# A change to a kernel

A Trainium2 kernel in Tile. Each change is traced through the code before it is run; then its result is given, and at the end why.

## The inputs

From the reference program:

~~~python
D_MODEL = 2048
BATCH = 1
SEQ = 256
DEPTH = 1
MEM_LEN = 256
RMS_EPS = 1e-6
MLSTM_HEADS = 4
MLSTM_WIDTH = D_MODEL // 2
MLSTM_V_DIM = MLSTM_WIDTH // MLSTM_HEADS
MLSTM_QK_DIM = MLSTM_V_DIM // 2
MLSTM_QK_WIDTH = MLSTM_HEADS * MLSTM_QK_DIM
MLSTM_CHUNK = 64
GATE_SOFTCAP = 15.0
RWKV_WIDTH = D_MODEL // 2
RWKV_HEAD = 64
RWKV_HEADS = RWKV_WIDTH // RWKV_HEAD
RWKV_DECAY_RANK = 64
RWKV_A_RANK = 64
RWKV_GATE_RANK = 160
RWKV_GN_EPS = 64e-5
MLSTM_COLS = (MLSTM_QK_WIDTH, MLSTM_QK_WIDTH, MLSTM_WIDTH, MLSTM_WIDTH, MLSTM_HEADS, MLSTM_HEADS)
RWKV_COLS = (RWKV_WIDTH, RWKV_WIDTH, RWKV_WIDTH, RWKV_DECAY_RANK, RWKV_A_RANK, RWKV_GATE_RANK)
MLSTM_TOTAL = sum(MLSTM_COLS)
RWKV_TOTAL = sum(RWKV_COLS)
GATE_TOTAL = 2 * D_MODEL
IN_COLS = MLSTM_TOTAL + RWKV_TOTAL + GATE_TOTAL
XATTN_HEADS = 4
XATTN_HEAD_DIM = 128
XATTN_WIDTH = XATTN_HEADS * XATTN_HEAD_DIM
D_FF = 4 * D_MODEL
CONV_WIDTH = 3
kernel_name = "hybrid_mlstm_rwkv7_gated_xattn_convffn"
~~~

The reference program's inputs, by name, type and shape:

~~~text
x: float32 [1, 256, 2048]
mem: float32 [1, 256, 2048]
mix_pre_norm: float32 [1, 2048]
w_in: float32 [1, 2048, 10536]
mlstm_b_i: float32 [1, 4]
mlstm_b_f: float32 [1, 4]
mlstm_head_norm: float32 [1, 1024]
rwkv_mu: float32 [1, 3360]
rwkv_w0: float32 [1, 1024]
rwkv_w_up: float32 [1, 64, 1024]
rwkv_a0: float32 [1, 1024]
rwkv_a_up: float32 [1, 64, 1024]
rwkv_g_up: float32 [1, 160, 1024]
rwkv_k_k: float32 [1, 1024]
rwkv_k_a: float32 [1, 1024]
rwkv_r_k: float32 [1, 16, 64]
rwkv_ln_g: float32 [1, 1024]
rwkv_ln_b: float32 [1, 1024]
w_branch_a: float32 [1, 1024, 2048]
w_branch_b: float32 [1, 1024, 2048]
w_mix_out: float32 [1, 2048, 2048]
mix_post_norm: float32 [1, 2048]
xattn_pre_norm: float32 [1, 2048]
mem_norm: float32 [1, 2048]
xattn_wq: float32 [1, 2048, 512]
xattn_wkv: float32 [1, 2048, 1024]
xattn_wo: float32 [1, 512, 2048]
xattn_post_norm: float32 [1, 2048]
ffn_pre_norm: float32 [1, 2048]
ffn_w_up: float32 [1, 2048, 16384]
ffn_conv_w: float32 [1, 3, 16384]
ffn_conv_b: float32 [1, 16384]
ffn_w_down: float32 [1, 8192, 2048]
ffn_post_norm: float32 [1, 2048]
~~~

## The kernel

This version passes the check below. Parts that the changes do not touch are left out, as marked.

~~~python
import math
from contextlib import ExitStack
import numpy as np
import concourse.bass as bass
import concourse.tile as tile
from concourse import mybir
F32 = mybir.dt.float32
F32R = mybir.dt.float32r
AF = mybir.ActivationFunctionType
ALU = mybir.AluOpType
AX = mybir.AxisListType
P = 128
D = 2048
S = 256
KD = D // P
EPS = 1e-6
GN_EPS = 64e-5
# ... lines 18 to 40 left out
        self.eng, self.fixed, self.per, self.spent = eng, fixed, per, 0.0
# ... lines 42 to 52 left out
class Spread:
# ... lines 54 to 56 left out
        self.bulk, self.back, self.chains = [], [], []
# ... lines 58 to 71 left out
    def add(self, gen, chain=0, phase=0, back=False, ahead_of=None):
        s = {"gen": gen, "done": False, "gap": chain, "next": self.tick + phase}
        if ahead_of in self.back:
            self.back.insert(self.back.index(ahead_of), s)
        else:
            (self.chains if chain else self.back if back else self.bulk).append(s)
        return s
# ... lines 79 to 96 left out
        for _ in range(n):
# ... lines 98 to 101 left out
    def need(self, s):
        while s and not s["done"]:
            if s in self.bulk:
                self._piece(self.bulk[0])
            elif s in self.back:
                self._piece(self.back[0])
            else:
                self._piece(s)
# ... lines 110 to 113 left out
def _layer(ctx, tc, nc, d, dbg):
    act, dve = Meter(nc.scalar, 200.0, 0.83), Meter(nc.vector, 70.0, 1.04)
    pool, pe, sp = nc.gpsimd, nc.tensor, nc.sync
    side = Spread(act, dve)
    cp = ctx.enter_context(tc.tile_pool(name="cp", bufs=1))
# ... lines 119 to 121 left out
    def U(name, shape=None, dt=F32):
        return mp.tile(shape or [P, 8, S], dt, tag="U", bufs=7, name=name)
    def T2(name, shape=None, dt=F32):
        return mp.tile(shape or [P, 2, S], dt, tag="T2", bufs=6, name=name)
# ... lines 126 to 129 left out
    def C(name, tag, shape=None, dt=F32):
        return mp.tile(shape or [P, S], dt, tag=tag, bufs=1, name=name)
    def small(name, shape, bufs=2):
        return mp.tile(shape, F32, tag="sm_" + name, bufs=bufs, name=name)
    def acc(name, shape=None):
        return pp.tile(shape or [P, 512], F32, tag="acc", bufs=4, name=name)
    def aux(name, shape=None):
        return pp.tile(shape or [P, 512], F32, tag="aux", bufs=4, name=name)
    def mm(out, lhsT, rhs, start=True, stop=True):
        pe.matmul(out, lhsT, rhs, start=start, stop=stop, skip_group_check=True)
    def keep_warm(n):
        q = aux("warm", [P, P])
        for _ in range(n):
# ... lines 143 to 150 left out
    def pcol(n, i=0, w=1):
        return par[:, PC[n] + i:PC[n] + i + w]
    def ccol(n, w, o=0):
        return con[:, CC[n] + o:CC[n] + o + w]
    ident = ccol("id", 128)
    E2 = [slice(0, 64), slice(64, 128)]
# ... lines 157 to 174 left out
    def rstd_of(out, ss, n, eps=EPS):
        v = small("var", [P, 8])[:, 0:out.shape[1]]
        dve.tensor_scalar(v, ss, 1.0 / n, eps, op0=ALU.mult, op1=ALU.add)
        pool.tensor_tensor(out, v, mhalf[:, 0:out.shape[1]], op=ALU.pow)
# ... lines 179 to 184 left out
    def split_gain(hi, lo, src, g):
        act.activation(hi, src, AF.Identity, scale=g)
        dve.scalar_tensor_tensor(lo, src, g, hi, op0=ALU.mult, op1=ALU.subtract)
    def bc(ap, n):
        return ap.unsqueeze(1).broadcast_to((ap.shape[0], n, ap.shape[1]))
    class Stat:
# ... lines 191 to 199 left out
        def add(self, src):
            if self.n == 0:
                self.start()
                act.activation(self.acc, src, AF.Square)
            else:
                q = self.square()
                act.activation(q, src, AF.Square)
                dve.tensor_add(self.acc, self.acc, q)
            self.n += 1
        def fold(self):
            dve.tensor_add(self.acc[:, 0], self.acc[:, 0], self.acc[:, 1])
        def last(self, src, tag, meanwhile):
            self.fold()
            sq = C("sql", tag, [P, 2, S])
# ... lines 214 to 249 left out
    def block(kind, srcs, xs, evac, before=None, cols=512, pool_=None, pre=None, bankwise=False, tail=0):
        blocks.append(dict(kind=kind, srcs=srcs, xs=xs, evac=evac, before=before, cols=cols,
                           pool=pool_ or acc, pre=pre, task=None, bankwise=bankwise, tail=tail))
# ... lines 253 to 473 left out
    M, tasks = {}, {}
# ... lines 475 to 509 left out
    def sm_rest(wa, gl0, gl1):
# ... lines 511 to 520 left out
        for i, (name, bias) in enumerate((("lw", "w0"), ("at", "a0"))):
            o = M[name] = U(name)
            for p4 in range(2):
                qs = [aux("zwa", [P, 2, S]) for _ in range(2)]
# ... lines 525 to 544 left out
    def gates():
# ... lines 546 to 605 left out
        for _ in range(4):
# ... lines 607 to 615 left out
        pw = U("pw", [P, 4, 384])
# ... lines 617 to 619 left out
        for _ in range(4):
            yield
        for h2 in range(2):
# ... lines 623 to 627 left out
            for j in range(2):
                h = h2 * 2 + j
                for (jt, dq), ci in CI.items():
                    o = jt * 256 + dq * 64 - jt * 128
                    dve.tensor_scalar(pw[:, h, o:o + 64], q[:, j, dq * 64:(dq + 1) * 64], cols[:, ci, h:h + 1], 0.0,
                                      op0=ALU.subtract, op1=ALU.max)
                yield
        for h in range(4):
            act.activation(pw[:, h], pw[:, h], AF.Exp, scale=-1.0)
        for o in (0, 256):
            for e in range(2):
                v = pw[E2[e], :, o + e * 64:o + e * 64 + 64]
                pool.tensor_mul(v, v, bc(ccol("im", 64)[E2[e]], 4))
            pool.memset(pw[E2[1], :, o:o + 64], 0.0)
        yield
    pce = cp.tile([P, 8, 4], F32, name="pce")
    def r_evac(hf):
        def gen(ps):
            if hf == 0:
                M["rr"] = U("rr")
            for g in range(2):
                pr = PR()
                dve.tensor_mul(pr, ps[g], bc(st0.rb, 2))
# ... lines 651 to 656 left out
    def k_evac(hf):
        def gen(ps):
            if hf == 0:
                M["KR"] = big("KR", [P, 8, 4, 2, 64])
                M["BK"] = big("BK", [P, 8, 4, 2, 64])
            kr = M["BK"].rearrange("p a c s t -> p a (c s t)")
            for g in range(2):
                pr = PR()
                dve.tensor_mul(pr, ps[g], bc(st0.rb, 2))
# ... lines 666 to 670 left out
            for g in range(2):
                tasks["k"] = side.add(k_group(hf * 4 + g * 2), back=True)
            if hf == 1:
                tasks["inv"] = side.add(inverses(), back=True)
        return gen
    def k_group(p0):
        yield from side.patience(tasks["smr"], 60)
        KR, BK, at, lw, rr = M["KR"], M["BK"], M["at"], M["lw"], M["rr"]
        ss = slice(p0, p0 + 2)
        yield from side.patience(tasks["gates"], 60)
        if p0 == 0:
            tables("natural_log_exp_and_others")
        if p0 % 4:
            kt = U("kt", [P, 4, 2, S])
            k2, kk, nr, ep = (kt[:, i] for i in range(4))
        else:
            kt = [C("kt", f"au{i}", [P, 2, 2, S]) for i in range(2)]
            k2, kk, nr, ep = (kt[i // 2][:, i % 2] for i in range(4))
        kr = BK.rearrange("p a c s t -> p a (c s t)")[:, ss, 0:S]
        f8 = lambda v: v.rearrange("p a (c t) -> p (a c) t", c=4)
        KR8, BK8 = (v[:, ss].rearrange("p a c s t -> p (a c) s t") for v in (KR, BK))
        cum = lw[:, ss]
        for j in range(2):
            dve.tensor_tensor_scan(cum[:, j], seg, cum[:, j], 0.0, op0=ALU.mult, op1=ALU.add)
        for j in range(2):
            act.activation(kk[:, j], kr[:, j], AF.Identity, scale=pcol("kk", p0 + j))
        act.activation(nr, kk, AF.Square)
        q = yield from head_sums("ssk", nr)
        dve.tensor_scalar(nr, q, 1e-24, None, op0=ALU.max)
        act.activation(ep, cum, AF.Exp, scale=DECAY)
        yield
        act.activation(nr, nr, AF.Ln)
        act.activation(nr, nr, AF.Exp, scale=-0.5)
        yield
        for j in range(2):
            act.activation(k2[:, j], at[:, p0 + j], AF.Identity, scale=pcol("ka", p0 + j), bias=oka[:, p0 + j:p0 + j + 1])
        dve.tensor_mul(kk, kk, nr)
        pool.tensor_mul(KR8[:, :, 1], f8(rr[:, ss]), f8(ep))
        dve.scalar_tensor_tensor(KR8[:, :, 0, 1:64], f8(kk)[:, :, 1:64], -1.0, f8(ep)[:, :, 0:63],
                                 op0=ALU.mult, op1=ALU.mult)
        pool.tensor_scalar(KR8[:, :, 0, 0], f8(kk)[:, :, 0], -1.0, None, op0=ALU.mult)
        pool.tensor_copy(pce[:, ss], ep.rearrange("p a (c t) -> p a c t", c=4)[:, :, :, 63])
        pool.tensor_mul(k2, kr, k2)
        yield
        act.activation(nr, cum, AF.Exp, scale=-DECAY)
        dve.tensor_mul(kk, kk, at[:, ss])
        yield
        for e in range(2):
            dve.tensor_mul(BK8[E2[e], :, e], f8(kk)[E2[e]], f8(nr)[E2[e]])
            pool.tensor_mul(BK8[E2[e], :, 1 - e], f8(k2)[E2[e]], f8(nr)[E2[e]])
        yield
        for j in range(2):
            dve.scalar_tensor_tensor(rr[:, p0 + j], rr[:, p0 + j], pcol("rk", p0 + j), k2[:, j], op0=ALU.mult, op1=ALU.mult)
        yield
    def head_sums(name, v):
        h, l = T2("hsh", dt=F32R), T2("hsl", dt=F32R)
        yield
        split(h, l, v)
        for _ in range(3):
            yield
        q = aux(name, [P, 2, S])
        for j in range(2):
            mm(q[:, j], bones, h[:, j], stop=False)
            mm(q[:, j], bones, l[:, j], start=False)
        return q
    def inverses():
        yield from side.patience(tasks["k"], 60)
        KR, BK = M["KR"], M["BK"]
        flat = lambda v: v.rearrange("p a b -> p (a b)")
        L = C("L", "au0", [P, 32, 32])
        pool.memset(L, 0.0)
        pool.memset(flat(L)[:, 0:1024:33], 1.0)
        comp = C("comp", "bg0", [P, 32, 32])
        for hc in range(4):
            hf, c0 = hc // 2, hc % 2 * 2
            q = aux("gramA", [P, 2, 4, 64])
            for ci in range(2):
                for j in range(4):
                    for e in range(2):
                        p = hf * 4 + j
                        mm(q[E2[e], ci, j], KR[E2[e], p, c0 + ci, 0], BK[E2[e], p, c0 + ci, e])
            o = comp[:, :, hc * 8:hc * 8 + 8].rearrange("p s u -> p u s")
            v = q.rearrange("p a j s -> p (a j) s")
            dve.tensor_scalar(o, v[:, :, 0:32], ccol("bd", 1), None, op0=ALU.mult)
            dve.scalar_tensor_tensor(o, v[:, :, 32:64], ccol("bd", 1, 32), o, op0=ALU.mult, op1=ALU.add)
            yield
        A = C("A", "au1", [P, 32, 32])
        dve.transpose(flat(A), flat(comp))
        yield
        tmp = C("tmp", "bg0", [P, 1024])
        for j in range(31):
            n = j + 1, 31 - j
            o = tmp[:, 0:n[0] * n[1]].rearrange("p (r i) -> p r i", r=n[0])
            dve.tensor_tensor(o, L[:, 0:j + 1, j].unsqueeze(2).broadcast_to((P,) + n),
                              A[:, j, j + 1:32].unsqueeze(1).broadcast_to((P,) + n), op=ALU.mult)
            dve.tensor_add(L[:, 0:j + 1, j + 1:32], L[:, 0:j + 1, j + 1:32], o)
            if j % 2:
                yield
        M["cmt"] = U("cmt", [P, 2, 32, 32])
        dve.transpose(flat(M["cmt"][:, 0]), flat(L))
        Lt = C("Lt", "au1", [P, 32, 32])
        act.copy(Lt, L.rearrange("p c i -> p i c"))
        yield
        dve.transpose(flat(M["cmt"][:, 1]), flat(Lt))
        M["inv"] = True
# ... lines 776 to 784 stand in the diff
                M["vT"], M["vt"] = U("vT"), U("vt", [P, 2, 1024])
            for g in range(2):
                p0 = hf * 4 + g * 2
                pr = PR()
                dve.tensor_mul(pr, ps[g], bc(st0.rb, 2))
                yield
                for j in range(2):
                    shiftmix(M["vT"][:, p0 + j], pr[:, j], 16 + p0 + j)
                yield
            for _ in range(4):
                yield
            for t in range(2):
                q = aux("vt", [P, 4, 128])
                for j in range(4):
                    pe.transpose(q[:, j], M["vT"][:, hf * 4 + j, t * P:(t + 1) * P], ident)
                act.copy(M["vt"][:, t, hf * 512:(hf + 1) * 512], q)
                yield
            M["v", hf] = True
            start_rwkv()
            tasks["bon", hf] = side.add(bonus(hf), back=True, ahead_of=tasks["inv"])
        return gen
    def bonus(hf):
        yield from side.patience(tasks["k"], 60)
        M["bv"] = M["vT"]
        for g in range(2):
            p0 = hf * 4 + g * 2
            q = yield from head_sums("bon", M["rr"][:, p0:p0 + 2])
# ... lines 812 to 944 stand in the diff
                yield from side.patience(tasks["k"], 12)
                M["qk"] = U("qk")
            qk = M["qk"]
            for g in range(2):
                o = qk[:, i * 4 + g * 2:i * 4 + g * 2 + 2]
                if i == 0:
                    dve.tensor_mul(o, ps[g], bc(st0.rb, 2))
                else:
                    dve.scalar_tensor_tensor(o, ps[g], 128 ** -0.5, bc(st0.rb, 2), op0=ALU.mult, op1=ALU.mult)
# ... lines 954 to 965 stand in the diff
        def gen(ps):
            if n == 0:
                M["vm"] = U("vm", [P, 2, 1024])
            for t in range(2):
                act.activation(M["vm"][:, t, n * 512:(n + 1) * 512], ps[t], AF.Copy, scale=st0.rc[:, t:t + 1])
            yield
        return gen
    def o_evac(n):
        def gen(ps):
            if n == 0:
                side.need(tasks["bon", 1])
                M["so"] = U("so", [P, 2, 1024])
            for t in range(2):
                act.activation(M["so"][:, t, n * 512:(n + 1) * 512], ps[t], AF.Sigmoid, scale=st0.rc[:, t:t + 1])
            yield
            if n == 1:
                yield from mlstm()
        return gen
    def mlstm():
        pw, vm, so = M["pw"], M["vm"], M["so"]
        M["pws"] = T2("pws")
        pool.tensor_add(M["pws"].rearrange("p a b -> p (a b)").rearrange("p (h q) -> p h q", h=4),
                        pw[:, :, 128:256], pw[:, :, 256:384])
        for t in range(2):
            js = [0] if t == 0 else [0, 1]
            qd = aux("den", [P, 4])
            pws = pw[:, :, 0:128]
            if t:
# ... lines 994 to 1044 stand in the diff
        split(gs[:, 0], gs[:, 1], gl0)
        act.copy(g3[0:32], gl1[0:32])
        dve.tensor_sub(g3[32:64], gl1[0:32], g3[0:32])
        act.copy(g3[64:96], gl1[0:32])
        yield
        yield
        for p2 in range(4):
            if p2 % 2 == 0:
                w = gup[p2 // 2]
                wh, wl = C("gwh", "bg0", [P, 2, 512], F32R), C("gwl", "bg1", [P, 512], F32R)
                split(wh[:, 0], wl, w[:, 0])
                act.copy(wh[0:32, 1], w[0:32, 1])
                dve.tensor_sub(wh[64:96, 1], w[0:32, 1], wh[0:32, 1])
                act.copy(wh[32:64, 1], w[0:32, 1])
                for _ in range(4):
                    yield
            s2 = slice(p2 * 2, p2 * 2 + 2)
            q = aux("zg", [P, 2, S])
            for j in range(2):
                c = slice(p2 % 2 * 256 + j * P, p2 % 2 * 256 + j * P + P)
                mm(q[:, j], wh[:, 0, c], gs[:, 0], stop=False)
# ... lines 1066 to 1072 stand in the diff
        def gen(ps):
            sg = [T2("sg") for _ in range(2)]
            M["sg", i, cb] = sg
            for g in range(2):
                dve.tensor_mul(sg[g], ps[g], bc(st0.rb, 2))
                act.activation(sg[g], sg[g], AF.Sigmoid)
                yield
        return gen
    def br_evac(i, cb):
        def gen(ps):
            sg = M["sg", i, cb]
            if cb == 0 and i == 0:
                M["pa"] = [U("pa0"), U("pa1")]
            if cb == 0 and i == 1:
                M["mg"] = [big("mgh", dt=F32R), big("mgl", dt=F32R)]
            for g in range(2):
                s2 = slice(cb * 4 + g * 2, cb * 4 + g * 2 + 2)
# ... lines 1090 to 1092 left out
                else:
                    dve.tensor_mul(sg[g], ps[g], sg[g])
                    dve.tensor_add(sg[g], sg[g], pa)
                    split(M["mg"][0][:, s2], M["mg"][1][:, s2], sg[g])
                yield
        return gen
    def y_evac(b, st, key, gname):
        def gen(ps):
            if b == 0:
                M[key] = [U("z0"), U("z1")]
            z = M[key][b // 2]
            last = [ps[1][:, 0], xo3["apart"]] if b == 3 and key == "z2" else []
            def carry(g, js=(0, 1)):
                for j in js:
                    m = (b % 2) * 4 + g * 2 + j
                    act.activation(z[:, m], last[j] if g and last else ps[g][:, j], AF.Copy, scale=pcol(gname, b * 4 + g * 2 + j))
# ... lines 1109 to 1120 left out
            if b == 3:
                yield from st.column_of_sums()
        return gen
    def part(v, k2):
        return v[k2 // 4][:, (k2 % 4) * 2:(k2 % 4) * 2 + 2]
    class Residual:
        def __init__(self, st, key, st2, hi, lo, gname, early):
# ... lines 1128 to 1130 left out
            self.task = side.add(self.run(), chain=2 if early else 0)
        def run(self):
            st, key, hi, lo, gname = self.a
            z, xr = M[key], M["xr"]
            for _ in range(10):
# ... lines 1136 to 1145 left out
            def parts(i, js=(0, 1)):
                for j in js:
                    k = i * 2 + j
                    act.activation(hi[:, k], part(xr, i)[:, j], AF.Identity, scale=pcol(gname, k))
                for j in js:
                    k = i * 2 + j
                    dve.scalar_tensor_tensor(lo[:, k], part(xr, i)[:, j], pcol(gname, k), hi[:, k],
                                             op0=ALU.mult, op1=ALU.subtract)
                self.ready = i + 1
            def scale(i):
                dve.tensor_mul(part(z, i), part(z, i), bc(rb, 2))
            def add(i):
                dve.tensor_add(part(xr, i), part(xr, i), part(z, i))
# ... lines 1159 to 1164 left out
            if self.early:
                scale(1)
                parts(0)
            else:
                parts(0)
                scale(1)
            yield
            for i in range(1, 8):
                if i == 1:
                    add(1)
                if i < 7:
                    scale(i + 1)
                    add(i + 1)
                parts(i)
                if i == 1 and not self.early:
                    side.more()
                if self.early:
                    self.st2.add(part(xr, i - 1))
                elif i == 6:
                    self.stats = side.add(self.squares(), chain=1)
                yield
            if self.early:
                self.st2.add(part(xr, 7))
                self.stats = side.add(self.st2.column_of_sums(1), chain=1)
        def squares(self):
# ... lines 1190 to 1192 left out
            for _ in range(2):
                yield
            yield from self.st2.finish(2)
        def wait(self, n):
            for _ in range(n):
# ... lines 1198 to 1200 left out
            side.need(self.task)
            side.need(self.stats)
# ... lines 1203 to 1207 left out
    for hf in range(2):
        block("fm", W("w_in", hf), xs0, r_evac(hf), pre=pre_r0 if hf == 0 else None)
    for hf in range(2):
        block("fm", W("w_in", 2 + hf), xs0, k_evac(hf))
    for hf in range(2):
        block("fm", W("w_in", 4 + hf), xs0, v_evac(hf))
    def drain_bulk():
        while side.bulk:
            side._piece(side.bulk[0])
    block("fm", W("w_in", 6), xs0, q_evac(0))
    block("fm", W("w_in", 7), xs0, q_evac(1), )
    for n in range(2):
        block("tm", W("w_in", 8 + n), xs0, vm_evac(n))
# ... lines 1221 to 1228 stand in the diff
    def mem_prep():
        M["mh"], M["ml"] = hT("mh"), hT("ml")
        ts = []
        for c in range(10):
            if c % 2 == 0 and c < 8:
                ts.append(C("mem", f"bg{c // 2 % 2}", [P, 4, S]))
                sp.dma_start(ts[c // 2], d["mem"][:, c * 2:c * 2 + 4])
            if c >= 2:
                t = ts[c // 2 - 1][:, c % 2 * 2:c % 2 * 2 + 2]
                for j in range(2):
                    k = c * 2 - 4 + j
                    split_gain(M["mh"][:, k], M["ml"][:, k], t[:, j], pcol("mg", k))
                stm.add(t)
            yield
        yield from stm.finish()
    def start_mem():
        tasks["mem"] = side.add(mem_prep(), chain=3)
    def gated(i, cb, before):
        xs = lambda k: (M[("ha", "hb")[i]][0][:, k], M[("ha", "hb")[i]][1][:, k])
        return block("fm", W("w_br", i * 4 + cb), xs, br_evac(i, cb), before=before)
    AHEAD = 2
    for i in range(2):
        for cb in range(4 + AHEAD):
            if cb >= AHEAD:
                before = None
                if cb == AHEAD:
                    before = need_hb if i else lambda: side.need(o1["task"])
# ... lines 1256 to 1259 left out
    def load_x():
        M["xr"] = [U("xr0"), U("xr1")]
        for i in range(2):
            sp.dma_start(M["xr"][i], d["x"][:, i * 8:i * 8 + 8])
    def mo_xs(k):
        if k == 12:
            side.need(br["task"])
# ... lines 1267 to 1272 left out
    def start_res1():
        side.need(tasks["mem"])
# ... lines 1275 to 1277 left out
    def kx_evac(ps):
        M["kT"] = [T2("kT") for _ in range(2)]
        for g in range(2):
            dve.tensor_mul(M["kT"][g], ps[g], bc(stm.rb, 2))
        yield
    def qx_evac(ps):
        M["qT"] = [T2("qT") for _ in range(2)]
        for g in range(2):
            act.copy(M["qT"][g], ps[g])
        tasks["sm"] = side.add(stagger([softmax(h) for h in range(4)]), chain=1)
        yield
    def vx_evac(ps):
        xv = C("xv", "bg0", [P, 2, 512])
        M["xv"] = [xv[:, t] for t in range(2)]
        for g in range(2):
            for t in range(2):
                act.activation(M["xv"][t][:, g * S:(g + 1) * S], ps[g][:, t], AF.Copy, scale=stm.rc[:, t:t + 1])
        yield
    def stagger(gens):
        live, left = [], list(gens)
        live.append(left.pop(0))
        next(live[0])
        yield
        yield from M["res"].wait(4)
        while live or left:
            if left:
                live.append(left.pop(0))
# ... lines 1305 to 1310 left out
    def softmax(h):
        qT, kT = M["qT"], M["kT"]
        q = aux("xsc", [P, 2, S])
        for t in range(2):
            mm(q[:, t], qT[h // 2][:, h % 2, t * P:(t + 1) * P], kT[h // 2][:, h % 2])
        mx = small("mx", [P, 2], bufs=4)
        dve.tensor_reduce(mx, q, axis=AX.X, op=ALU.max)
        yield
        if h == 0:
            yield from M["res"].wait(4)
            M["spr"] = C("spr", "bg1", [P, 2, 2, S])
            M["sx"] = small("sx", [P, 2, 2], bufs=1)
            for i, sc in enumerate((128 ** -0.5, -128 ** -0.5)):
                dve.tensor_scalar(M["sx"][:, i], stx.rc, sc, None, op0=ALU.mult)
# ... lines 1325 to 1327 left out
        ps_ = small("psum", [P, 2])
        for t in range(2):
            act.activation(pr[:, t], q[:, t], AF.Exp, scale=sx[:, 0, t:t + 1], bias=mx[:, t:t + 1], accum_out=ps_[:, t:t + 1])
        dve.reciprocal(ps_, ps_)
        for t in range(2):
            dve.tensor_scalar(pr[:, t], pr[:, t], ps_[:, t:t + 1], None, op0=ALU.mult)
        yield
        q = aux("xpT", [P, 2, S])
        for t in range(2):
            for mt in range(2):
                pe.transpose(q[:, mt, t * P:(t + 1) * P], pr[:, t, mt * P:(mt + 1) * P], ident)
        if h % 2 == 0:
            M["pTs", h // 2] = C("pT", f"au{h // 2}", [P, 2, 2, S])
        M["pT", h] = M["pTs", h // 2][:, h % 2]
        act.copy(M["pT", h], q)
        yield
    def xo():
        M["oT"] = U("oT", [P, 2, 4, S], F32R)
        for h2 in range(2):
            q = aux("xo", [P, 2, S])
            for j in range(2):
                h = h2 * 2 + j
                for mt in range(2):
                    mm(q[:, j], M["xv"][mt][:, h * P:(h + 1) * P], M["pT", h][:, mt], start=(mt == 0), stop=(mt == 1))
            split(M["oT"][:, 0, h2 * 2:h2 * 2 + 2], M["oT"][:, 1, h2 * 2:h2 * 2 + 2], q)
# ... lines 1353 to 1357 left out
    def need_o():
        side.need(tasks["sm"])
        side.need(xv["task"])
        side.need(side.add(xo()))
# ... lines 1362 to 1365 left out
    def start_ffn():
        M["cv"] = C("cv", "ysb0", [P, 4, P])
        act.dma_start(M["cv"], d["conv"])
        side.need(xo3["task"])
# ... lines 1370 to 1376 left out
    def fu_evac(b):
        def gen(ps):
            us = [C("us", f"bg{g}", [P, 2, S]) for g in range(2)]
            tt = [[C("tg", f"m{j}") for j in range(2)], [C("tu", f"mt{j}") for j in range(2)]]
# ... lines 1381 to 1393 left out
            if b == 0:
                yield from M["res"].wait(30)
# ... lines 1396 to 1449 left out
    def x_tokens():
        M["xt"] = []
        for f in range(4):
            if f % 2 == 0:
                M["xt"].append(U("xt", [P, 2, 1024]))
            for t in range(2):
                q = aux("xt", [P, 4, P])
                for j in range(4):
                    k = f * 4 + j
                    pe.transpose(q[:, j], M["xr"][k // 8][:, k % 8, t * P:(t + 1) * P], ident)
                act.copy(M["xt"][f // 2][:, t, f % 2 * 512:f % 2 * 512 + 512], q.rearrange("p a b -> p (a b)"))
                yield
    def load_gain():
        M["gain"] = mp.tile([P, D], F32, tag="hT", bufs=2, name="gain")
        sp.dma_start(M["gain"], d["fpg"].partition_broadcast(P))
    def fd_evac(n):
        def gen(ps):
            if n:
                z = mp.tile([P, 2, 1024], F32, tag="hT", bufs=2, name="z3")
            else:
                z = U("z3", [P, 2, 1024])
            M["z3", n] = z
            if n == 0:
                M["ssq"], M["rco"] = small("ssq", [P, 2, 4], bufs=1), small("rco", [P, 2], bufs=1)
            ssq, rco = M["ssq"], M["rco"]
            def squares(g):
                jk = T2("jk", [P, 512])
                act.activation(jk, ps[g], AF.Square, accum_out=ssq[:, g // 2, n * 2 + g % 2:n * 2 + g % 2 + 1])
            def gain(g):
                c = slice(g % 2 * 512, g % 2 * 512 + 512)
                dve.tensor_mul(z[:, g // 2, c], ps[g], M["gain"][:, n * 1024 + c.start:n * 1024 + c.stop])
            def finish(t):
                ss = small("sso", [P, 1], bufs=2)
                dve.tensor_reduce(ss, ssq[:, t], axis=AX.X, op=ALU.add)
                rstd_of(rco[:, t:t + 1], ss, D)
            def result(t, c):
                f = slice(c % 2 * 512, c % 2 * 512 + 512)
                x, z_ = M["xt"][c // 2][:, t, f], M["z3", c // 2][:, t, f]
                if t and c == 1:
                    act.activation(z_, z_, AF.Copy, scale=rco[:, t:t + 1])
                    pool.tensor_add(x, x, z_)
                else:
                    dve.scalar_tensor_tensor(x, z_, rco[:, t:t + 1], x, op0=ALU.mult, op1=ALU.add)
                (act if t and c != 1 else sp).dma_start(d["out"][t, :, c * 512:c * 512 + 512], x)
# ... lines 1494 to 1517 left out
    for n in range(2):
        block("tm", W("w_fd", n), ax(n), fd_evac(n), cols=1024, pool_=acc if n else aux,
# ... lines 1520 to 1526 left out
def _ptile(v):
    return np.ascontiguousarray(v.reshape(-1, P).T)
def constants():
# ... lines 1530 to 1533 left out
    con[:, CC["sm"]:CC["sm"] + 64] = (i % 64)[:, None] < j[None]
    con[:, CC["im"]:CC["im"] + 64] = (i % 64)[:, None] <= j[None]
    con[:, CC["bd"]:CC["bd"] + 64] = (i % 64)[:, None] // 32 == j[None] // 32
    return con
def prepare(i):
# ... lines 1539 to 1553 left out
    put("hn", _ptile(f["mlstm_head_norm"][0]))
# ... lines 1555 to 1561 left out
    put("lng", _ptile(f["rwkv_ln_g"][0]))
    put("lnb", _ptile(f["rwkv_ln_b"][0]))
# ... lines 1564 to 1575 left out
    o["a_up"] = f["rwkv_a_up"][0]
    o["g_up"] = f["rwkv_g_up"][0]
    o["w_br"] = np.concatenate([_blocks(f["w_branch_a"][0], 512), _blocks(f["w_branch_b"][0], 512)], 0)
    o["w_mo"] = _blocks(f["w_mix_out"][0], 512)
    kv = f["xattn_wkv"][0]
    o["w_xk"], o["w_xv"] = _blocks(kv[:, :512], 512), _blocks(kv[:, 512:], 512)
    o["w_xq"] = _blocks(f["xattn_wq"][0], 512)
    o["w_xo"] = _blocks(f["xattn_wo"][0], 512)
    fu = f["ffn_w_up"][0].reshape(D, 2, 32, 256).transpose(0, 2, 1, 3).reshape(D, 2 * DFF)
    o["w_fu"] = _blocks(fu, 512)
    o["w_fd"] = _blocks(f["ffn_w_down"][0], 1024)
    return o
def kernel(**inputs):
# ... lines 1589 to 1595 stand in the diff
    with tile.TileContext(nc) as tc:
        layer(tc, d)
    r = run_bass_kernel_spmd(nc, [arrays], core_ids=[0])
    return np.asarray(r.results[0]["out_0_dram"]).reshape(1, S, D)
~~~

## The check

Each version is built for the chip and then run in the instruction-level simulator with its race detector on. The run must end, and the outputs must be finite and agree with the reference within bounds. A version can fail by a data race, a semaphore race, a deadlock, NaN or inf, wrong values, a read of memory that it has not written, or a refusal by the build. The simulator fills memory that was never written with NaN and refuses most reads of bytes that still belong to an earlier tile. Tile gives a tile its slot at its first write; tiles of one tag take their slots in the order in which the code first writes them, while other ready work may be reordered; a deadlock over slots is found when the kernel is built. The race detector takes semaphore waits and drains, with what follows from them, as order. Queue order serves between TensorE's matmuls and transposes, except in the row-tile case below; on another engine it does not order a compute instruction's write after an earlier compute instruction's read, whatever the distance. It also counts as data races, when nothing orders them, two engines on one PSUM bank and 32-partition quadrant, reads included; two matmuls from different row tiles of one tiling mode into one bank and quadrant; and two Pool instructions in which different Q7 cores both read or both write the same 16 partitions, the cores being counted from each operand's start partition. A wait on an engine's compute instruction covers its earlier compute instructions. Most reads of SBUF or PSUM bytes last written under another tensor's name are refused, padding included.

## Change 1, to the kernel above

~~~diff
--- before.py
+++ after.py
@@ -776,9 +776,8 @@
         start_rwkv()
         yield
     def start_rwkv():
-        for hf in range(2):
-            if M.get("inv") and ("v", hf) in M and hf not in tasks:
-                tasks[hf] = side.add(rwkv(hf), chain=3, phase=4 + hf)
+        if M.get("inv") and ("v", 0) in M and ("v", 1) in M and "r" not in tasks:
+            tasks["r"] = side.add(rwkv(), chain=GAP, phase=4)
     def v_evac(hf):
         def gen(ps):
             if hf == 0:
@@ -812,133 +811,193 @@
             dve.tensor_mul(M["bv"][:, p0:p0 + 2], q, M["vT"][:, p0:p0 + 2])
             yield
     T = [cp.tile([P, 4, 64], F32, name=f"T{hf}") for hf in range(2)]
-    def rwkv(hf):
-        KR, BK = M["KR"], M["BK"]
+    GAP = 4
+    def rwkv():
+        KR, BK, vt, cmt = M["KR"], M["BK"], M["vt"], M["cmt"]
         sm, im = ccol("sm", 64), ccol("im", 64)
-        p0 = hf * 4
         flat = lambda ap: ap.rearrange("p a t -> p (a t)")
         bd = bc(ccol("bd", 64), 4).rearrange("p j (b s) -> p j b s", b=2)
-        def heads():
+        H = range(2)
+        heads = [(hf, j, e) for hf in H for j in range(4) for e in H]
+        bg = [C("bg", f"bg{hf}", [P, 2, 512]) for hf in H]
+        bkt = [bg[hf][:, 0].rearrange("p (j t) -> p j t", j=4) for hf in H]
+        gx = [C("gx", f"gx{hf}", [P, 512]) for hf in H]
+        gr = [[v.rearrange("p (e j t) -> p e j t", e=2, j=4) for v in (bg[hf][:, 1], gx[hf])] for hf in H]
+        au = [C("au", f"au{hf}", [P, 2, 2, 4, 64]) for hf in H]
+        ab, uv = [v[:, 0] for v in au], [v[:, 1] for v in au]
+        m = [C("m", f"m{hf}", [P, 2, 4, 32]) for hf in H]
+        mt = [C("mt", f"mt{hf}", [P, 4, 64]) for hf in H]
+        ysb = [None, None]
+        def gram(c, hf):
+            qs = [aux("gram", [P, 4, 128]) for _ in H]
             for j in range(4):
-                for e in range(2):
-                    yield j, e
-        ysb = None
+                for e in H:
+                    mm(qs[e][:, j], flat(BK[E2[e], hf * 4 + j, c]), flat(KR[E2[e], hf * 4 + j, c]))
+            def evac():
+                for e in H:
+                    dve.tensor_mul(ab[hf][:, e], qs[e][:, :, 0:64], bc(sm, 4))
+                    dve.tensor_mul(gr[hf][c % 2][:, e], qs[e][:, :, 64:128], bc(im, 4))
+            return evac
+        def turn(q, c, hf, js):
+            for j in js:
+                pe.transpose(q[:, j - js[0]], flat(BK[:, hf * 4 + j, c]), ident)
+        def inverse(c, hf, k):
+            return cmt[:, k, :, hf * 16 + c * 4:hf * 16 + c * 4 + 4].rearrange("p s j -> p j s")
+        def diagonal(c):
+            for hf in H:
+                dve.tensor_scalar(m[hf][:, 0], inverse(c, hf, 0), ccol("bd", 1), None, op0=ALU.mult)
+        def transposed(c):
+            for hf in H:
+                dve.tensor_mul(mt[hf].rearrange("p j (b s) -> p j b s", b=2),
+                               inverse(c, hf, 1).unsqueeze(2).broadcast_to((P, 4, 2, 32)), bd)
+        def values(c):
+            for hf in H:
+                v = vt[E2[c % 2], c // 2, hf * 512:(hf + 1) * 512].rearrange("p (j e v) -> p e j v", j=4, e=2)
+                for e in H:
+                    act.copy(uv[hf][E2[1 - e], e], v[:, e])
+        def level1(c, more):
+            q = aux("lv1", [P, 512])
+            v = q[:, 0:256].rearrange("p (h j s) -> p h j s", h=2, j=4)
+            if more:
+                turn(q[:, 256:512].rearrange("p (j t) -> p j t", j=2), c, 1, (0, 1))
+            for hf, j, e in heads:
+                mm(v[E2[e], hf, j], ab[hf][E2[e], e, j], m[hf][E2[e], 0, j])
+            def evac():
+                for hf in H:
+                    act.copy(m[hf][:, 1], v[:, hf])
+                if more:
+                    act.copy(flat(bkt[1][:, 0:2]), q[:, 256:512])
+            return evac
+        evs = [gram(0, hf) for hf in H]
+        for ev in evs:
+            ev()
+        yield
+        diagonal(0)
+        transposed(0)
+        values(0)
+        yield
+        level1(0, True)()
+        yield
         for c in range(4):
+            more = c < 3
             if c % 2 == 0:
-                ysb = C(f"ysb{hf}", f"ysb{hf}", [P, 8, 64])
-            bg = C("bg", f"bg{hf}", [P, 2, 512])
-            bkt = bg[:, 0].rearrange("p (j t) -> p j t", j=4)
-            gr = bg[:, 1].rearrange("p (e j t) -> p e j t", e=2, j=4)
-            if c < 3:
-                q = aux("bkt", [P, 4, 128])
-                for j in range(4):
-                    pe.transpose(q[:, j], flat(BK[:, p0 + j, c]), ident)
-                act.copy(bkt, q)
-            au = C("au", f"au{hf}", [P, 2, 2, 4, 64])
-            ab, uv = au[:, 0], au[:, 1]
-            qs = [aux("gram", [P, 4, 128]) for _ in range(2)]
-            for j, e in heads():
-                mm(qs[e][:, j], flat(BK[E2[e], p0 + j, c]), flat(KR[E2[e], p0 + j, c]))
-            for e in range(2):
-                dve.tensor_mul(ab[:, e], qs[e][:, :, 0:64], bc(sm, 4))
-                dve.tensor_mul(gr[:, e], qs[e][:, :, 64:128], bc(im, 4))
-                yield
-            m, mt = C("m", f"m{hf}", [P, 2, 4, 32]), C("mt", f"mt{hf}", [P, 4, 64])
-            m, t1 = m[:, 0], m[:, 1]
-            inv = [M["cmt"][:, k, :, hf * 16 + c * 4:hf * 16 + c * 4 + 4].rearrange("p s j -> p j s") for k in range(2)]
-            dve.tensor_scalar(m, inv[0], ccol("bd", 1), None, op0=ALU.mult)
-            dve.tensor_mul(mt.rearrange("p j (b s) -> p j b s", b=2), inv[1].unsqueeze(2).broadcast_to((P, 4, 2, 32)), bd)
-            v = M["vt"][E2[c % 2], c // 2, hf * 512:(hf + 1) * 512].rearrange("p (j e v) -> p e j v", j=4, e=2)
-            for e in range(2):
-                act.copy(uv[E2[1 - e], e], v[:, e])
-            yield
-            q = aux("lv1", [P, 4, 32])
-            for j, e in heads():
-                mm(q[E2[e], j], ab[E2[e], e, j], m[E2[e], j])
-            act.copy(t1, q)
-            q = aux("X", [P, 4, 64])
-            for j, e in heads():
-                mm(q[E2[e], j], ab[E2[1 - e], e, j], uv[E2[1 - e], e, j])
-            for e in range(2):
-                act.copy(uv[E2[e], e], q[E2[e]])
+                ysb = [C(f"ysb{hf}", f"ysb{hf}", [P, 8, 64]) for hf in H]
+            q = aux("lv2", [P, 512])
+            v = q[:, 0:256].rearrange("p (h j s) -> p h j s", h=2, j=4)
+            ev = []
+            if more:
+                turn(q[:, 256:512].rearrange("p (j t) -> p j t", j=2), c, 1, (2, 3))
+                ev.append(gram(c + 1, 0))
+            for hf, j, e in heads:
+                mm(v[e * 64:e * 64 + 32, hf, j], m[hf][E2[e], 1, j], mt[hf][E2[e], j, 32:64])
+            x = aux("X", [P, 2, 4, 64])
+            for hf, j, e in heads:
+                mm(x[E2[e], hf, j], ab[hf][E2[1 - e], e, j], uv[hf][E2[1 - e], e, j], start=(hf == 0 and j == 0),
+                   stop=(c == 0))
             if c:
-                q = aux("X0", [P, 4, 64])
-                for j, e in heads():
-                    mm(q[E2[e], j], KR[E2[e], p0 + j, c, 0], T[hf][E2[e], j])
-                for e in range(2):
-                    dve.tensor_add(uv[E2[e], e], uv[E2[e], e], q[E2[e]])
-            yield
-            q = aux("lv2", [P, 4, 32])
-            for j, e in heads():
-                mm(q[e * 64:e * 64 + 32, j], t1[E2[e], j], mt[E2[e], j, 32:64])
-            for e in range(2):
-                r = slice(e * 64, e * 64 + 32)
-                dve.tensor_copy(mt[r, :, 32:64], q[r])
-            yield
-            q = aux("U", [P, 4, 64])
-            for j, e in heads():
-                mm(q[E2[e], j], mt[E2[e], j], uv[E2[e], e, j])
-            act.copy(uv[E2[0], 0], q[E2[0]])
-            dve.tensor_copy(uv[E2[1], 1], q[E2[1]])
-            yield
-            if c < 3:
-                q2 = aux("Tn", [P, 4, 64])
-                for j, e in heads():
-                    mm(q2[E2[e], j], bkt[:, j, e * 64:e * 64 + 64], uv[:, e, j])
+                for hf, j, e in heads:
+                    mm(x[E2[e], hf, j], KR[E2[e], hf * 4 + j, c, 0], T[hf][E2[e], j], start=False)
+            for hf in H:
+                for e in H:
+                    r = slice(e * 64, e * 64 + 32)
+                    dve.tensor_copy(mt[hf][r, :, 32:64], v[r, hf])
+                    act.copy(uv[hf][E2[e], e], x[E2[e], hf])
+            if more:
+                act.copy(flat(bkt[1][:, 2:4]), q[:, 256:512])
+            for f in ev:
+                f()
+            yield
+            if more:
+                diagonal(c + 1)
+            yield
+            if c == 2:
+                yield from turned(0, ysb_done)
+                yield
+            q = aux("U", [P, 2, 4, 64])
+            ev = []
+            if more:
+                qb = aux("bkt", [P, 4, 128])
+                turn(qb, c, 0, (0, 1, 2, 3))
+                ev.append(gram(c + 1, 1))
+            for hf, j, e in heads:
+                mm(q[E2[e], hf, j], mt[hf][E2[e], j], uv[hf][E2[e], e, j])
+            for hf in H:
+                act.copy(uv[hf][E2[0], 0], q[E2[0], hf])
+                dve.tensor_copy(uv[hf][E2[1], 1], q[E2[1], hf])
+            if more:
+                act.copy(bkt[0], qb)
+            for f in ev:
+                f()
+            yield
+            if more:
+                transposed(c + 1)
+            yield
+            if more:
+                q = aux("Tn", [P, 2, 4, 64])
+                for hf, j, e in heads:
+                    mm(q[E2[e], hf, j], bkt[hf][:, j, e * 64:e * 64 + 64], uv[hf][:, e, j])
+            qy = aux("Y", [P, 2, 4, 64])
+            for hf, j, e in heads:
+                mm(qy[E2[e], hf, j], gr[hf][c % 2][:, e, j], uv[hf][:, e, j], start=(hf == 0 and j == 0), stop=(c == 0))
+            if c:
+                for hf, j, e in heads:
+                    mm(qy[E2[e], hf, j], KR[E2[e], hf * 4 + j, c, 1], T[hf][E2[e], j], start=False)
+            f = level1(c + 1, c + 1 < 3) if more else None
+            if more:
+                for hf in H:
+                    pcb = pce[:, hf * 4:hf * 4 + 4, c].unsqueeze(2).broadcast_to((P, 4, 64))
+                    if c:
+                        dve.tensor_add(T[hf], T[hf], q[:, hf])
+                        dve.tensor_mul(T[hf], T[hf], pcb)
+                    else:
+                        dve.tensor_mul(T[hf], q[:, hf], pcb)
             cr = E2[c % 2]
-            ye = ysb.rearrange("p (a b) v -> p b a v", b=2)
-            qy = [aux("Y", [P, 4, 64]) for _ in range(2)]
-            for j, e in heads():
-                mm(qy[e][cr, j], gr[:, e, j], uv[:, e, j], start=(j == 0), stop=(c == 0))
-            if c:
-                for j, e in heads():
-                    mm(qy[e][cr, j], KR[E2[e], p0 + j, c, 1], T[hf][E2[e], j], start=False)
-            for e in range(2):
-                act.copy(ye[cr, e], qy[e][cr])
-            if c < 3:
-                pcb = pce[:, p0:p0 + 4, c].unsqueeze(2).broadcast_to((P, 4, 64))
-                if c:
-                    dve.tensor_add(T[hf], T[hf], q2)
-                    dve.tensor_mul(T[hf], T[hf], pcb)
-                else:
-                    dve.tensor_mul(T[hf], q2, pcb)
-            yield
-            if c % 2 == 0:
-                continue
-            if c == 1:
-                side.need(tasks["bon", hf])
-                bv = M["bv"]
-            tt = c // 2
-            y = ysb
+            for hf in H:
+                ye = ysb[hf].rearrange("p (a b) v -> p b a v", b=2)
+                for e in H:
+                    act.copy(ye[cr, e], qy[E2[e], hf])
+            if f:
+                f()
+            yield
+            if more:
+                values(c + 1)
+            yield
+            if c % 2:
+                ysb_done = ysb
+                yield from norm(ysb, [gr[hf][1].rearrange("p e j t -> p (e j) t") for hf in H])
+        yield from turned(1, ysb)
+        tasks["hb"] = side.add(hb_split(), back=True)
+    def norm(ysb, sqs):
+        for hf, y in enumerate(ysb):
             mean = small("gm", [P, 8])
             dve.tensor_reduce(mean, y, axis=AX.X, op=ALU.add)
             dve.tensor_scalar(mean, mean, -1.0 / 64, None, op0=ALU.mult)
             dve.tensor_add(y, y, mean.unsqueeze(2).broadcast_to((P, 8, 64)))
-            yield
-            bg = C("bg", f"bg{hf}", [P, 2, 512])
-            sq = bg[:, 0].rearrange("p (a b) -> p a b", a=8)
-            act.activation(sq, y, AF.Square)
+            act.activation(sqs[hf], y, AF.Square)
+            yield
+        rs = []
+        for hf in range(2):
             var = small("gv", [P, 8])
-            dve.tensor_reduce(var, sq, axis=AX.X, op=ALU.add)
-            r = small("gr", [P, 8])
-            rstd_of(r, var, 64, GN_EPS)
-            yield
-            dve.tensor_mul(y, y, r.unsqueeze(2).broadcast_to((P, 8, 64)))
-            yield
-            yield
-            q = aux("yT", [P, 4, 128])
+            dve.tensor_reduce(var, sqs[hf], axis=AX.X, op=ALU.add)
+            rs.append(small("gr", [P, 8]))
+            rstd_of(rs[hf], var, 64, GN_EPS)
+        yield
+        for hf, y in enumerate(ysb):
+            dve.tensor_mul(y, y, rs[hf].unsqueeze(2).broadcast_to((P, 8, 64)))
+        yield
+    def turned(tt, ysb):
+        for hf in range(2):
+            side.need(tasks["bon", hf])
+        qs = [aux("yT", [P, 4, 128]) for _ in range(2)]
+        for hf, y in enumerate(ysb):
             for j in range(4):
-                pe.transpose(q[:, j], y[:, j * 2:j * 2 + 2].rearrange("p a b -> p (a b)"), ident)
-            z = bg[:, 1].rearrange("p (j t) -> p j t", j=4)
+                pe.transpose(qs[hf][:, j], y[:, j * 2:j * 2 + 2].rearrange("p a b -> p (a b)"), ident)
+        for hf in range(2):
             for j in range(4):
-                act.activation(z[:, j], q[:, j], AF.Identity, scale=pcol("lng", p0 + j), bias=pcol("lnb", p0 + j))
-            yield
-            bvs = bv[:, p0:p0 + 4, tt * P:(tt + 1) * P]
-            dve.tensor_add(bvs, bvs, z)
-            yield
-        M["r", hf] = True
-        if ("r", 1 - hf) in M:
-            tasks["hb"] = side.add(hb_split(), back=True)
+                p = hf * 4 + j
+                o = M["bv"][:, p, tt * P:(tt + 1) * P]
+                dve.scalar_tensor_tensor(o, qs[hf][:, j], pcol("lng", p), o, op0=ALU.mult, op1=ALU.add)
+        yield
     def q_evac(i):
         def gen(ps):
             if i == 0:
@@ -954,12 +1013,14 @@
                 yield
             if i == 1:
                 side.need(tasks["gates"])
-                for h in range(4):
-                    q = aux("sc", [P, 384])
-                    for jt in range(2):
-                        mm(q[:, jt * 256:jt * 256 + 256 - jt * 128], qk[:, 4 + h, jt * 128:(jt + 1) * 128],
-                           qk[:, h, jt * 128:256])
-                    dve.tensor_mul(M["pw"][:, h], M["pw"][:, h], q)
+                for h2 in range(2):
+                    qs = [aux("sc", [P, 384]) for _ in range(2)]
+                    for h in (h2 * 2, h2 * 2 + 1):
+                        for jt in range(2):
+                            mm(qs[h % 2][:, jt * 256:jt * 256 + 256 - jt * 128], qk[:, 4 + h, jt * 128:(jt + 1) * 128],
+                               qk[:, h, jt * 128:256])
+                    for h in (h2 * 2, h2 * 2 + 1):
+                        dve.tensor_mul(M["pw"][:, h], M["pw"][:, h], qs[h % 2])
                     yield
         return gen
     def vm_evac(n):
@@ -994,51 +1055,50 @@
                 pws = M["pws"].rearrange("p a b -> p (a b)").rearrange("p (h q) -> p h q", h=4)
             for h in range(4):
                 mm(qd[:, h:h + 1], pws[:, h], ones)
+            qn = [aux("num", [P, 2, 256]) for _ in range(2)]
+            for h in range(4):
+                for i, jt in enumerate(js):
+                    o = jt * 256 + t * 128 - jt * 128
+                    mm(qn[h // 2][:, h % 2], pw[:, h, o:o + 128], vm[:, jt, h * 256:(h + 1) * 256],
+                       start=(i == 0), stop=(i == len(js) - 1))
             rd = small("rd", [P, 4])
             act.activation(rd, qd, AF.Abs)
             dve.tensor_max(rd, rd, enm[:, t])
             dve.reciprocal(rd, rd)
-            yield
-            for h2 in range(2):
-                q = aux("num", [P, 2, 256])
-                for j in range(2):
-                    h = h2 * 2 + j
-                    for i, jt in enumerate(js):
-                        o = jt * 256 + t * 128 - jt * 128
-                        mm(q[:, j], pw[:, h, o:o + 128], vm[:, jt, h * 256:(h + 1) * 256],
-                           start=(i == 0), stop=(i == len(js) - 1))
-                ssh = small("ssh", [P, 2])
-                jk = T2("jk")
-                for j in range(2):
-                    h = h2 * 2 + j
-                    act.activation(jk[:, j], q[:, j], AF.Square, scale=rd[:, h:h + 1], accum_out=ssh[:, j:j + 1])
-                r = small("rh", [P, 2])
-                rstd_of(r, ssh, 256)
-                dve.tensor_mul(r, r, rd[:, h2 * 2:h2 * 2 + 2])
-                for j in range(2):
-                    h = h2 * 2 + j
-                    o = so[:, t, h * 256:(h + 1) * 256]
-                    dve.scalar_tensor_tensor(o, q[:, j], r[:, j:j + 1], o, op0=ALU.mult, op1=ALU.mult)
+            ssh = small("ssh", [P, 4])
+            for h in range(4):
+                if h % 2 == 0:
+                    jk = T2("jk")
+                act.activation(jk[:, h % 2], qn[h // 2][:, h % 2], AF.Square, scale=rd[:, h:h + 1],
+                               accum_out=ssh[:, h:h + 1])
+            r = small("rh", [P, 4])
+            rstd_of(r, ssh, 256)
+            dve.tensor_mul(r, r, rd)
+            for h in range(4):
+                o = so[:, t, h * 256:(h + 1) * 256]
+                dve.scalar_tensor_tensor(o, qn[h // 2][:, h % 2], r[:, h:h + 1], o, op0=ALU.mult, op1=ALU.mult)
+            for _ in range(4):
                 yield
         ha = [U(f"ha{i}", dt=F32R) for i in range(2)]
         M["ha"] = ha
-        for k2 in range(4):
-            q = aux("haT", [P, 2, S])
-            for j in range(2):
-                k = k2 * 2 + j
+        for k4 in range(2):
+            qs = [aux("haT", [P, 2, S]) for _ in range(2)]
+            for j in range(4):
                 for t in range(2):
-                    pe.transpose(q[:, j, t * P:(t + 1) * P], so[:, t, k * P:(k + 1) * P], ident)
-            for j in range(2):
-                k = k2 * 2 + j
-                split_gain(ha[0][:, k], ha[1][:, k], q[:, j], pcol("hn", k))
+                    k = k4 * 4 + j
+                    pe.transpose(qs[j // 2][:, j % 2, t * P:(t + 1) * P], so[:, t, k * P:(k + 1) * P], ident)
+            for j in range(4):
+                k = k4 * 4 + j
+                split_gain(ha[0][:, k], ha[1][:, k], qs[j // 2][:, j % 2], pcol("hn", k))
+            yield
             yield
     def hb_split():
         side.need(o1["task"])
         gl0, gl1 = M["gl"]
         gup = [C("gup", f"au{i}", [P, 2, 512]) for i in range(2)]
         for i, w in enumerate(gup):
-            pool.dma_start(w[:, 0], d["g_up"][0:128, i * 512:i * 512 + 512])
-            pool.dma_start(w[0:32, 1], d["g_up"][128:160, i * 512:i * 512 + 512])
+            sp.dma_start(w[:, 0], d["g_up"][0:128, i * 512:i * 512 + 512])
+            sp.dma_start(w[0:32, 1], d["g_up"][128:160, i * 512:i * 512 + 512])
         hb = [U(f"hb{i}", dt=F32R) for i in range(2)]
         M["hb"] = hb
         gs, g3 = T2("gs", dt=F32R), C("g3", "m0", dt=F32R)
@@ -1066,7 +1126,9 @@
                 mm(q[:, j], wh[:, 0, c], gs[:, 1], start=False, stop=False)
                 mm(q[:, j], wl[:, c], gs[:, 0], start=False, stop=False)
                 mm(q[:, j], wh[0:96, 1, c], g3[0:96], start=False)
-            dve.tensor_mul(M["bv"][:, s2], M["bv"][:, s2], q)
+            for j in range(2):
+                p = p2 * 2 + j
+                dve.scalar_tensor_tensor(M["bv"][:, p], M["bv"][:, p], pcol("lnb", p), q[:, j], op0=ALU.add, op1=ALU.mult)
             split(hb[0][:, s2], hb[1][:, s2], M["bv"][:, s2])
             yield
     def gate_evac(i, cb):
@@ -1221,8 +1283,7 @@
     for n in range(2):
         o1 = block("tm", W("w_in", 10 + n), xs0, o_evac(n))
     def need_hb():
-        for hf in range(2):
-            side.need(tasks[hf])
+        side.need(tasks["r"])
         side.need(tasks["hb"])
     sty = Stat("sty")
     stm = Stat("stm", "ysb0")
@@ -1589,7 +1650,7 @@
     import concourse.bacc as bacc
     from concourse.bass_utils import run_bass_kernel_spmd
     arrays = {f"in_{k}_dram": np.ascontiguousarray(v) for k, v in prepare(inputs).items()}
-    nc = bacc.Bacc("TRN2", target_bir_lowering=False, num_devices=1, dynamic_dma_scratch_size=8192)
+    nc = bacc.Bacc("TRN2", target_bir_lowering=False, num_devices=1, dynamic_dma_scratch_size=4096)
     d = {k[3:-5]: nc.dram_tensor(k, v.shape, mybir.dt.from_np(v.dtype), kind="ExternalInput").ap()
          for k, v in arrays.items()}
     d["out"] = nc.dram_tensor("out_0_dram", (2, P, D), F32, kind="ExternalOutput").ap()
~~~

### Trace

1. The diff, hunk by hunk:
- `start_rwkv` adds one task `tasks["r"]` instead of two, once `inv` and both `v` keys exist.
- `rwkv` handles both halves together. Tags `bg0/1`, new `gx0/1` (2 KiB each), `au0/1`, `m0/1`, `mt0/1` and `ysb0/1` are used; PSUM tag `aux` (4 banks) carries gram, lv1, lv2, X, U, bkt, Tn, Y and yT. The separate `X0` bank and its DVE add are gone.
- `norm` and `turned` split off; `lnb` leaves `turned`.
- `q_evac` pairs the `sc` tiles; `mlstm` computes four heads at a time, with small tiles now `[P, 4]`; `haT` is paired.
- `hb_split` loads `g_up` on `sp`, and the gate multiply adds `lnb`.
- `need_hb` waits for `tasks["r"]`; DMA scratch goes from 8192 to 4096 bytes.

2. Names and start order. Is `tasks["bon", 1]` present when `turned` asks for it? `v_evac(1)` calls `start_rwkv()` and then adds the bonus task. The shown `Spread.add` only appends the generator, so the body runs later. `turned(0)` is reached in trip c=2, far behind. `GAP` is assigned in `_layer` before generators are advanced.

3. Space. `gx0` and `gx1` are 512 × 4 = 2048 bytes each per partition, 4096 in all. The scratch gives back 8192 − 4096 = 4096. The small tiles grow by a few bytes inside padding. The net is about zero; the full total cannot be formed from the printed lines.

4. PSUM slots, four of them. Start: `gram(0,0)` and `gram(0,1)` take 2+2, and their evacuations follow. First section of c=0: lv2, two gram tiles, X make 4; every one is read before the yield. U section: `qb`, two gram tiles, `q`, again 4. Last section: Tn, Y, lv1 make 3. `turned` takes 2, `mlstm` takes 1+2. No tile of these waits for a fifth before its reader is written, so the shown sections form no slot cycle.

5. Does `gram(c + 1, 0)` overwrite `ab[0]` before X(c) reads it? The matmuls are emitted within `gram`, but the `ab` writes sit in `evac`, called by `for f in ev: f()` after the X matmuls. Tile sees the read first and orders the DVE write behind it. For hf=1 the evacuation comes after U. Trip c=3 makes none.

6. `gr[hf][c % 2]`: at c=1 parity 1 is read by Y(1), then `norm` squares into `gr[hf][1]`. `gram(2)` filled parity 0 during c=1. `gram(3)` writes parity 1 in c=2, after `norm` has finished. `bkt[1][:, 0:2]` for c+1 is written in `level1(c+1)`'s evac, after Tn(c) reads; `[:, 2:4]` follows in the next trip before Tn. All halves are filled on c=0, 1, 2.

7. `ysb` at c=2: the new tile object shares a one-slot tag with `ysb_done`. Its first write is `act.copy(ye[cr, e], ...)` late in c=2; `turned(0, ysb_done)` reads the old one before U of the same trip. The slot becomes free before the new write, so no cycle arises.

8. Accumulation bits in X: `start=(hf == 0 and j == 0)` fires for e=0 on partitions 0-63 and for e=1 on 64-127. Tile `[P, 2, 4, 64]` is 2 × 4 × 64 × 4 = 2048 bytes, one bank. The other seven blocks per e find clear bits and overwrite. At c≥1 the `start=False` matmuls add. The numbers are right if the writes land in turn. Y uses the same pattern.

9. Do the writes into X come from one row tile? The first group is `mm(x[E2[e], hf, j], ab[hf][E2[1 - e], e, j], uv[hf][E2[1 - e], e, j], ...)`. For e=0 the operands start at partition 64: K=64, M=64, row tile 64, output partitions 0-63. The second group, from c=1, is `mm(x[E2[e], hf, j], KR[E2[e], hf * 4 + j, c, 0], T[hf][E2[e], j], start=False)`. For e=0 the operands start at partition 0: K=64, M=64, row tile 0, output partitions 0-63 of the same bank. For e=1 the row tiles are 0 and then 64, output 64-127. Both groups use 64×64 mode.

10. Is anything ordering these two groups? The Trainium skill's PSUM page says different row tiles may not access one bank at the same time, that software must synchronise them, and that the collision gives an error or wrong sums. TensorE queue order does not serve here. A wait would have to depend on the X matmuls finishing. The KR matmul waits for DVE's T update, written at the end of trip c−1, before these X matmuls are issued. `KR` was finished long before. The first readers of `x`, `act.copy(uv...)`, come after both groups. At c=1 the closest conflicting pair for e=0 is X at (hf=1, j=3, e=0), row 64, and KR at (0, 0, 0), row 0, with one matmul between them. Nothing closes this. The removed code wrote `X` and `X0` into separate tiles, hence separate banks, and added on DVE.

11. The same question for Y: `gr[...][:, e, j]` has K=128, and the following KR matmul has K=64 at row 64e. Those are different tiling modes, and the K=64 ones for one e share a row tile. lv1, lv2 and U have row tile 64e with output in the quadrants of e, so two row tiles never meet in a quadrant. Gram keeps each e in its own bank. Transposes in the lv banks are K=128. X is the only bad place.

12. Remaining places. In `turned`, `scalar_tensor_tensor` has one PSUM tensor input and one SBUF; the gate multiply likewise. The algebra is (g·y + bv + lnb)·gate, as before. `ssh`, `rd`, `rh` all have four columns. `sp.dma_start` of `g_up` neither casts nor transposes. Whether another task takes `bg` during the longer hold depends on left-out lines.

13. Weighing: steps 9 and 10 give an unordered write pair from two row tiles of one mode into one bank and quadrant, on every schedule, first at c=1. The builder has no shown reason to refuse it, and the values could come out right in the simulator, but the race detector should report it. A data race is forecast.

Verdict before the run: it fails with a data race (chance of passing: 6 in 100).

### Result

The version failed with a data race.

~~~text
PsumBankConflict: PSUM bank conflict (core 0): PE WRITE(X_4172) and the earlier PE WRITE(X_4172) both use PSUM bank 4, partitions 0-31, and nothing orders them: the earlier instruction is PE instruction #2639 and engine PE is only synchronized with PE instructions through #2537. PSUM collision: two Tensor Engine matmuls from different row tiles (stationary operands at SBUF partitions 64 and 0, tiling mode 64x64) write the same PSUM bank quadrant (partitions 0-63 and 0-63) without ordering. The PE array runs different row tiles of one tiling mode concurrently; on trn2 this is NRT error 1004 (PSUM_COLLISION) at 4 or more fp32 columns per matmul and silently wrong sums at 1-2 columns.
Prior Instruction I-4187 :  PE Matmult out=[dt.float32@X_4172_set+448:[[512, 64], [1, 64]]] in=[dt.float32@au_3417_set+66240:[[1024, 64], [1, 64]], dt.float32@au_3417_set+65728:[[1024, 64], [1, 64]]] start_tensor_calc=False stop_tensor_calc=False tile_size=(64, 64) tile_position=(64, 0) 
Current Instruction I-4189 :  PE Matmult out=[dt.float32@X_4172_set:[[512, 64], [1, 64]]] in=[dt.float32@T0_100_set:[[256, 64], [1, 64]], dt.float32@KR_1344_set+128:[[4096, 64], [1, 64]]] start_tensor_calc=False stop_tensor_calc=True tile_size=(64, 64) tile_position=(0, 0) 
~~~

## Trying a fix

Steps 8 to 10 found this fault. I-4187 is the `ab`/`uv` matmul at hf=1, j=3, e=0 (offset 448, row tile 64); I-4189 is the `KR`/`T0` matmul at hf=0, j=0 (offset 0, row tile 0). Both write X_4172, bank 4. The state term needs its own bank, added on DVE.

~~~diff
--- before.py
+++ after.py
@@ -893,9 +893,5 @@
             x = aux("X", [P, 2, 4, 64])
             for hf, j, e in heads:
-                mm(x[E2[e], hf, j], ab[hf][E2[1 - e], e, j], uv[hf][E2[1 - e], e, j], start=(hf == 0 and j == 0),
-                   stop=(c == 0))
-            if c:
-                for hf, j, e in heads:
-                    mm(x[E2[e], hf, j], KR[E2[e], hf * 4 + j, c, 0], T[hf][E2[e], j], start=False)
+                mm(x[E2[e], hf, j], ab[hf][E2[1 - e], e, j], uv[hf][E2[1 - e], e, j])
             for hf in H:
                 for e in H:
@@ -907,4 +903,11 @@
             for f in ev:
                 f()
+            if c:
+                x0 = aux("X0", [P, 2, 4, 64])
+                for hf, j, e in heads:
+                    mm(x0[E2[e], hf, j], KR[E2[e], hf * 4 + j, c, 0], T[hf][E2[e], j])
+                for hf in H:
+                    for e in H:
+                        dve.tensor_add(uv[hf][E2[e], e], uv[hf][E2[e], e], x0[E2[e], hf])
             yield
             if more:
~~~

Within X and within X0 each half of the partitions now has one row tile, so the reported pair is gone. X0 is a fifth `aux` tile in the section, but lv2, both grams and X have all their readers written before its first matmul, so no slot cycle should form. The add has one PSUM input and precedes U. No SBUF is added. The remaining risk is a later race or wrong value that the early stop hid. Chance of passing: 83 in 100.

The patched version passed the check.

The run confirms that, with `KR`/`T` in its own `X0` bank, the conflict is gone, no later fault shows, and the fifth `aux` tile causes no slot deadlock. The patch cures the fault. It takes back the merged accumulation and its saved DVE adds, but keeps both halves in one tile and the rest of the change. The simulator pass settles nothing about the chip.

## Why change 1 failed

The deciding rule is in the message and in the Trainium skill's PSUM page: different row tiles of one tiling mode must not access one bank and quadrant at the same time, and software must order them. The earlier kernel kept the two products in separate tiles, `X` and `X0`, and added them on DVE. On a chip the failing version would be exposed: each matmul writes 64 fp32 columns, and at 4 or more the page gives error 1004 (not run).

The trace in hindsight. Steps 9 and 10 decided it: the row tiles 64 and 0 in one bank, and the pair (hf=1, j=3, e=0) against (0, 0, 0) with one matmul between, match I-4187 and I-4189. The first result shows that neither queue order nor the earlier T update gave order here. Steps 3 and 12 left the space total and the `bg` tags open on left-out lines; both versions built, and the patched version passed. Step 11's clearance of `Y` was not tested by the first message, since the reported pair in `X` comes before the first mixed `Y` group. The patched version leaves the `Y` lines as they were and passes, so the check bears that step out.

To carry over. When two products that had separate PSUM tiles are merged into one accumulation, compare the start partitions of both groups' operands for each output quadrant. If they differ within one tiling mode, TensorE queue order does not protect the bank.
